# A change to a kernel

A Trainium2 kernel in Tile. Each change is traced through the code before it is run; then its result is given, and at the end why.

## The inputs

From the reference program:

~~~python
D_MODEL = 1024
BATCH = 1
SEQ = 1024
DEPTH = 2
MIX_WIDTH = D_MODEL
PLE_DIM = 256
QBLOCK = 128
EPS = 1e-6
W_A = MIX_WIDTH // 4
POOL_WINDOWS = (2, 4, 8, 16)
N_POOL_GROUPS = 4
POOL_GC = W_A // N_POOL_GROUPS
W_B = MIX_WIDTH - W_A
DV_B = 128
H_B = W_B // DV_B
DK_B = DV_B // 2
B_ROT = DK_B // 4
ROPE_THETA = 500000.0
W_C = MIX_WIDTH // 2
DV_C = 128
H_C = W_C // DV_C
D_NOPE = 128
D_ROPE = 64
DQK_C = D_NOPE + D_ROPE
Q_LORA = 256
KV_LORA = 128
MLA_THETA = 10000.0
W_D = MIX_WIDTH - W_C
DK_D = 128
DV_D = 128
H_D = W_D // DV_D
CONV_K = 4
CHUNK = 64
CONV_CH = H_D * (2 * DK_D + DV_D)
EVEN_WIDTHS = (W_A, W_A, 2 * H_B * DK_B, 2 * H_B * DK_B, H_B * DV_B, W_B)
ODD_WIDTHS = (Q_LORA, KV_LORA, D_ROPE, W_C, CONV_CH, H_D, H_D, W_D)
kernel_name = "hybrid_pool_diffattn_mla_gdn_trunk"
~~~

The reference program's inputs, by name, type and shape:

~~~text
x: float32 [1, 1024, 1024]
p: float32 [2, 1, 1024, 256]
positions: int32 [1, 1024]
norm_g: float32 [2, 1024]
ple_w_gate: float32 [2, 1024, 1024]
ple_w_proj: float32 [2, 256, 1024]
ev_w_in: float32 [1, 1024, 3584]
ev_pool_w: float32 [1, 4, 64, 64]
ev_pool_scale: float32 [1, 256]
ev_q_norm: float32 [1, 64]
ev_k_norm: float32 [1, 64]
ev_lambda: float32 [1, 4, 64]
ev_subln: float32 [1, 128]
ev_w_out: float32 [1, 1024, 1024]
od_w_in: float32 [1, 1024, 3016]
od_q_a_norm: float32 [1, 256]
od_w_uq: float32 [1, 256, 768]
od_kv_a_norm: float32 [1, 128]
od_w_ukv: float32 [1, 128, 1024]
od_q_norm: float32 [1, 192]
od_k_norm: float32 [1, 192]
od_conv_w: float32 [1, 4, 1536]
od_a_log: float32 [1, 4]
od_dt_bias: float32 [1, 4]
od_o_norm: float32 [1, 128]
od_w_out: float32 [1, 1024, 1024]
~~~

## The kernel

This version passes the check below. Parts that the changes do not touch are left out, as marked.

~~~python
import math
from contextlib import ExitStack
import numpy as np
import concourse.bass as bass
import concourse.tile as tile
from concourse import mybir
from concourse._compat import with_exitstack
F32 = mybir.dt.float32
F32R = mybir.dt.float32r
I32 = mybir.dt.int32
AF = mybir.ActivationFunctionType
ALU = mybir.AluOpType
AX = mybir.AxisListType
PSUM = bass.MemoryType.PSUM
DRAM = bass.MemoryType.DRAM
EPS = 1e-6
NEG = -1e30
P = 128
T_ = 1024
D = 1024
NT = T_ // P
KC = D // P
C_ID, C_MASK, C_ONE, C_LE, C_GT, C_INVF, C_ICNT, C_IW = 0, 128, 640, 768, 896, 1024, 1064, 1096
C_END = 1098
LAM_INIT = 0.8 - 0.6 * math.exp(0.0)
BANKS = dict(acc=2, s=2, tr=1, o=1, x=2)
WINDOWS = (2, 4, 8, 16)
ROOT = (8.0 / 3) ** 4
# ... lines 29 to 37 left out
    f32 = np.power(np.float32(10000.0), -np.arange(32, dtype=np.float32) * np.float32(2.0 / 64))
    c[:, C_INVF:C_INVF + 40] = np.concatenate([f8, f32])[None, :]
    for b in range(2):
        for p in range(P):
            w = WINDOWS[2 * b + p // 64]
            c[p, C_ICNT + 16 * b:C_ICNT + 16 * b + 16] = 1.0 / np.minimum(np.arange(16) + 1, w)
            c[p, C_IW + b] = 1.0 / w
    return c
@with_exitstack
def trunk_kernel(ctx, tc, a, out, layers=2):
    nc = tc.nc
    v, s, g, pe, dma = nc.vector, nc.scalar, nc.gpsimd, nc.tensor, nc.sync
    cp = ctx.enter_context(tc.tile_pool(name="const", bufs=1))
    wp = ctx.enter_context(tc.tile_pool(name="weights", bufs=9))
    pp = ctx.enter_context(tc.tile_pool(name="psum", bufs=2, space=PSUM))
    dp = ctx.enter_context(tc.tile_pool(name="scratch", bufs=1, space=DRAM))
    uid = [0]
    pools = {}
    def nm(p):
        uid[0] += 1
        return f"{p}{uid[0]}"
    def open_pool(name, side="left"):
        st = ExitStack()
        p = st.enter_context(tc.tile_pool(name=name, bufs=1, side=side, reuse_waits="tile"))
        return st, p
    def T(tag, bufs, shape=(512,), dt=F32, pool=None, parts=P):
        return (pool or pools["y"]).tile([parts, *shape], dt, tag=tag, bufs=bufs, name=nm(tag))
    def S(tag, n, bufs=4):
        return pools["sm"].tile([P, n], F32, tag="s_" + tag, bufs=bufs, name=nm(tag))
    def bank(tag):
        return pp.tile([P, 512], F32, tag=tag, bufs=BANKS[tag], name=nm(tag))
    def xt():
        return T("x", 32, dt=F32R, pool=pools["x"])
    cst = cp.tile([P, C_END], F32, name="cst")
    ident = cst[:, C_ID:C_ID + P]
    ones = cst[:, C_ONE:C_ONE + P]
    LE, GT = cst[:, C_LE:C_LE + P], cst[:, C_GT:C_GT + P]
    def vec(pool, name, ap, n):
        t = pool.tile([P, n], F32, name=name)
        dma.dma_start(t, ap)
        return t
    def row(pool, name, ap, n):
        t = pool.tile([P, n], F32, name=name)
        dma.dma_start(t, ap.partition_broadcast(P))
        return t
    def rsqrt(x, n, tag):
        y, t = S(tag + "y", n), S("newton", 16, 2)[:, 0:n]
        v.tensor_scalar(y.bitcast(I32), x.bitcast(I32), -0.5, 1597463007.0, ALU.mult, ALU.add)
        for c in (1.0, 9.0 / 64):
            v.tensor_tensor(out=t, in0=y, in1=y, op=ALU.mult)
            v.scalar_tensor_tensor(out=t, in0=t, scalar=c, in1=x, op0=ALU.mult, op1=ALU.mult)
            v.scalar_tensor_tensor(out=t, in0=t, scalar=-10.0 / 3, in1=t, op0=ALU.add, op1=ALU.mult)
            v.scalar_tensor_tensor(out=y, in0=t, scalar=5.0, in1=y, op0=ALU.add, op1=ALU.mult)
        return y
    def mean_rsqrt(ss, n, width, tag):
        m = S(tag + "m", n, 2)
        v.tensor_scalar(m, ss, ROOT / width, ROOT * EPS, ALU.mult, ALU.add)
        return rsqrt(m, n, tag)
    def copy(i, out_, in_):
        if i % 2 == 0:
            s.copy(out_, in_)
        else:
            v.tensor_copy(out_, in_)
    def split(hi, lo, src, scale=None):
        if scale is None:
            s.copy(hi, src)
            v.tensor_tensor(out=lo, in0=src, in1=hi.bitcast(F32), op=ALU.subtract)
        else:
            s.activation(hi, src, AF.Identity, scale=scale)
            v.scalar_tensor_tensor(out=lo, in0=src, scalar=scale, in1=hi.bitcast(F32),
                                   op0=ALU.mult, op1=ALU.subtract)
    def mm3(ps, lh, ll, rh, rl, first, last):
        pe.matmul(ps, lh, rh, start=first, stop=False)
        pe.matmul(ps, lh, rl, start=False, stop=False)
        pe.matmul(ps, ll, rh, start=False, stop=last)
    def stage(src):
        raw = wp.tile([P, 512], F32, tag="raw", bufs=4, name=nm("raw"))
        dma.dma_start(raw, src)
        return raw
    def wload(ap, c0, n, nk=KC, row=0):
        res = []
        for k in range(row, row + nk):
            raw = wp.tile([P, 512], F32, tag="raw", bufs=4, name=nm("raw"))[:, :n]
            hi = wp.tile([P, 512], F32R, tag="hi", name=nm("wh"))[:, :n]
            lo = wp.tile([P, 512], F32R, tag="lo", name=nm("wl"))[:, :n]
            dma.dma_start(raw, ap[k * P:(k + 1) * P, c0:c0 + n])
            split(hi, lo, raw)
            res.append((hi, lo))
        return res
    def proj_tok(act, w, t, n, ps):
        h, c = divmod(t, 4)
        sl = slice(c * P, c * P + P)
        for k in range(len(w)):
            xh, xl = act[k][h]
            mm3(ps[:, :n], xh[:, sl], xl[:, sl], w[k][0][:, :n], w[k][1][:, :n], k == 0, k == len(w) - 1)
    def proj_T(act, w, j, h, ps, order=None):
        sl = slice(j * P, j * P + P)
        ks = order or list(range(len(w)))
        for i, k in enumerate(ks):
            xh, xl = act[k][h]
            mm3(ps, w[k][0][:, sl], w[k][1][:, sl], xh, xl, i == 0, i == len(ks) - 1)
    def token_rstd(sums):
        ps = bank("o")
        for c in range(4):
            pe.matmul(ps[:, c:c + 1], sums[:, c * P:(c + 1) * P], ones[:, 0:1], start=True, stop=True)
        return mean_rsqrt(ps[:, 0:4], 4, D, "tok")
    def token_row(dst, cols, dg):
        v.tensor_tensor(out=dg.rearrange("p (c d) -> p c d", c=4), in0=ident.unsqueeze(1).to_broadcast([P, 4, P]),
                        in1=cols.unsqueeze(2).to_broadcast([P, 4, P]), op=ALU.mult)
        ps = bank("o")
        pe.matmul(ps, ones, dg, start=True, stop=True)
        s.copy(dst, ps)
    def rope_tables(pool, lo, n, tmp, tab=None):
        ct, st = [(tab or pool.tile)([P, NT, 2 * n], F32, name=nm(i)) for i in ("cos", "sin")]
        acc = st.rearrange("p t n -> p (t n)")[:, 0:NT * n]
        fr = ct.rearrange("p t n -> p (t n)")[:, 0:NT * n]
        ang, part, ti = tmp(F32), tmp(F32), tmp(I32)
# ... lines 155 to 178 left out
        for half in range(2):
# ... lines 180 to 182 left out
        return ct, st
    def rope(eng, x, tmp, ct, st, groups, n):
        nt = x.shape[1]
        def tb(t, lo, hi):
            return t[:, :, lo:hi].unsqueeze(2).to_broadcast([P, nt, groups, hi - lo])
        eng.tensor_tensor(out=tmp[:, :, :, 0:n], in0=x[:, :, :, n:2 * n], in1=tb(st, 0, n), op=ALU.mult)
        eng.tensor_tensor(out=tmp[:, :, :, n:2 * n], in0=x[:, :, :, 0:n], in1=tb(st, n, 2 * n), op=ALU.mult)
        eng.tensor_tensor(out=x, in0=x, in1=tb(ct, 0, 2 * n), op=ALU.mult)
        eng.tensor_tensor(out=x, in0=x, in1=tmp, op=ALU.add)
    def softmax_rows(mms, w, scale, m):
# ... lines 193 to 206 left out
        return pm, sums
    def attend(pm, nblk, vals, ps, banks=("tr",)):
        def product(c, pt):
            for blk in range(4 * c, min(4 * c + 4, nblk)):
                pe.matmul(ps, pt[:, (blk % 4) * P:(blk % 4 + 1) * P], vals(blk), start=blk == 0, stop=blk == nblk - 1)
        last = None
# ... lines 213 to 223 left out
    def scratch(n):
        return [[dp.tile([P, 512], F32, name=f"{n}_{k}_{h}") for h in range(2)] for k in range(KC)]
    cat = [scratch("cat0"), scratch("cat1")]
    ple = [scratch("ple0"), scratch("ple1")]
    res1 = scratch("res1")
    rstd = [cp.tile([P, NT], F32, name=f"rstd{i}") for i in range(2)]
    hrstd = [cp.tile([P, NT], F32, name=f"hrstd{i}") for i in range(2)]
    def set_rstd(layer, h, r):
        v.tensor_copy(rstd[layer][:, 4 * h:4 * h + 4], r)
        v.tensor_scalar(hrstd[layer][:, 4 * h:4 * h + 4], r, 0.5, None, ALU.mult)
# ... lines 234 to 236 left out
    PW, PBUFS = [T_ + 16], {0: 2, 1: 1}
# ... lines 238 to 243 left out
    npos = cp.tile([P, 48], F32, name="npos")
    ps = bank("tr")
# ... lines 246 to 252 left out
    def load_x(h, k, sums):
        raw = slots[h][k]
        dma.dma_start(raw, a["xT"][k * P:(k + 1) * P, h * 512:(h + 1) * 512])
        hi, lo = xt(), xt()
        split(hi, lo, raw, ng[:, k:k + 1])
        hn[k][h] = (hi, lo)
        if k == 0:
            s.activation(sums, raw, AF.Square)
        else:
            sq = T("z", 2)
            s.activation(sq, raw, AF.Square)
            v.tensor_tensor(out=sums, in0=sums, in1=sq, op=ALU.add)
    def finish_x(h, sums):
        set_rstd(0, h, token_rstd(sums))
        token_row(rrow[h], rstd[0][:, 4 * h:4 * h + 4], T("sq", 3))
    L = T_ + 16
# ... lines 269 to 271 left out
    def pool_in(ps, j, h):
        if j < 2:
            v.tensor_tensor(out=px[j][:, 16 + 512 * h:528 + 512 * h], in0=ps, in1=rrow[h], op=ALU.mult)
            return
        ag, th = pg[2 * (j - 2) + h], T("z", 2)
        v.tensor_tensor(out=ag, in0=ps, in1=rrow[h], op=ALU.mult)
        s.activation(th, ag, AF.Tanh, scale=0.5)
        v.scalar_tensor_tensor(out=ag, in0=th, scalar=1.0, in1=ag, op0=ALU.add, op1=ALU.mult)
# ... lines 280 to 309 left out
    neglam = yp.tile([P, 1], F32, name="neglam")
# ... lines 311 to 317 left out
    grow = yp.tile([P, 2, 16], F32, name="grow")
    gcol = yp.tile([P, 2], F32, name="gcol")
    v.memset(gcol, 1.0)
    cosq, sinq = [[yp.tile([P, NT, 16], F32, name=nm(n)) for _ in range(2)] for n in ("cosq", "sinq")]
    for j, n in enumerate(("ev_q_norm", "ev_k_norm")):
        dma.dma_start(grow[:, j, :], a[n].rearrange("o d -> (o d)")[0:16].partition_broadcast(P))
        for lo in (0, 64):
# ... lines 325 to 334 left out
    pw = yp.tile([P, 2, P], F32, name="pw")
# ... lines 336 to 341 left out
        def shift_add(dst, src, sh, lo):
            g.tensor_tensor(out=dst[lo:P, sh:L], in0=src[lo:P, sh:L], in1=src[lo:P, 0:L - sh], op=ALU.add)
            g.memset(dst[lo:P, 0:sh], 0.0)
# ... lines 345 to 361 left out
    def even_proj(hd, st):
# ... lines 363 to 394 left out
        def transposes(h):
            Q, K = T("Q", 3, (4, 512), F32R), T("K", 4, (2, 512), F32R)
# ... lines 397 to 418 left out
        transposes(0)
        yield
        products(3)
        norms(1)
        yield
        transposes(1)
        yield
    def even_attn(hd, st):
        o, ss, fac, prob = [None] * 2, [None] * 2, {}, {}
        def scores(i):
            h, c = divmod(i, 4)
            if c == 0:
                o[h], ss[h] = T("o", 2), S("oss", 4)
            w = (i + 1) * P
            qs = slice(c * P, c * P + P)
            pr = []
            for m in range(2):
                def mms(cc, n, ps, m=m):
                    q, k = st["Q"][h], st["K"][cc]
                    pe.matmul(ps[:, 0:n], q[:, m, qs], k[:, m, 0:n], start=True, stop=False)
                    pe.matmul(ps[:, 0:n], q[:, 2 + m, qs], k[:, m, 0:n], start=False, stop=True)
                pr.append(softmax_rows(mms, w, 0.125, m))
            (p0, s0), (p1, s1) = pr
            r0, r1, cc = S("r0", 1), S("r1", 1), S("cc", 1)
            v.reciprocal(r1, s1)
            v.reciprocal(r0, s0)
            v.tensor_scalar(cc, r1, s0, neglam, ALU.mult, ALU.mult)
            v.scalar_tensor_tensor(out=p0[:, 0:w], in0=p1[:, 0:w], scalar=cc, in1=p0[:, 0:w], op0=ALU.mult, op1=ALU.add)
            fac[i], prob[i] = r0, p0
        def values(i):
            h, c = divmod(i, 4)
            qs = slice(c * P, c * P + P)
            po = bank("o")[:, 0:P]
            attend(prob[i], i + 1, lambda blk: st["V"][blk // 4][:, (blk % 4) * P:(blk % 4 + 1) * P], po, ("tr", "x"))
            s.activation(o[h][:, qs], po, AF.Identity, scale=fac[i])
            s.activation(T("th", 2, (P,)), o[h][:, qs], AF.Square, accum_out=ss[h][:, c:c + 1])
            if c < 3:
                return
            r = mean_rsqrt(ss[h], 4, 128, "on")
            v.tensor_tensor(out=r, in0=r, in1=hrstd[0][:, 4 * h:4 * h + 4], op=ALU.mult)
            for c in range(4):
                qs = slice(c * P, c * P + P)
                v.scalar_tensor_tensor(out=o[h][:, qs], in0=o[h][:, qs], scalar=r[:, c:c + 1], in1=st["G"][h][:, qs],
                                       op0=ALU.mult, op1=ALU.mult)
        def finish(h):
            tr = bank("tr")
            for c in range(4):
                qs = slice(c * P, c * P + P)
                pe.transpose(tr[:, qs], o[h][:, qs], ident)
            ct = T("sq", 3)
            s.activation(ct, tr, AF.Identity, scale=subln)
            dma.dma_start(cat[0][2 + hd][h], ct)
        for i in range(NT):
            scores(i)
            if i:
                values(i - 1)
            if i == 6:
                finish(0)
            yield
        values(NT - 1)
        yield
        finish(1)
        yield
    def ple_proj(layer, slot, outs):
        pT = [[None, None] for _ in range(2)]
        for h in range(2):
            for k in range(2):
                hi, lo = slot(), slot()
                split(hi, lo, stage(a["pT"][layer, k * P:(k + 1) * P, h * 512:(h + 1) * 512]))
                pT[k][h] = (hi, lo)
        yield
        for gq in range(2):
            w = wload(a["ple_w_proj"][layer], 512 * gq, 512, nk=2)
            for j in range(4):
                for h in range(2):
                    ps, t = bank("acc"), outs()
                    proj_T(pT, w, j, h, ps)
                    copy(h * (1 - layer), t, ps)
                    dma.dma_start(ple[layer][4 * gq + j][h], t)
                yield
    def fresh():
        return dict(Q=[], K=[], V=[], G=[])
    def step(*gens):
        for it in gens:
            next(it, None)
    st = fresh()
    ahead = even_proj(0, st)
    step(ahead)
    even_pool(0)
    step(ahead)
    even_pool(1)
    step(ahead, ahead)
    done = iter(())
    for hd in range(6):
# ... lines 513 to 516 left out
        else:
            ahead = ple_proj(0, xt, lambda: T("z", 2, (2, 512))[:, 0])
        step(at, at, ahead, late, done, at, at, ahead, at, at, ahead, at, ahead, at, at)
        done = at
    step(done)
    step(*[ahead] * 32)
    ystack.close()
    def out_stage(layer, w_out, res, nxt, beside=None):
        stk, pools["y"] = open_pool(f"out{layer}")
        pools["sm"] = pools["y"] if layer == 0 else gp
        ca = [[None, None] for _ in range(KC)]
        order = [0, 1, 2, 3, 4, 5, 6, 7] if layer == 0 else [4, 5, 6, 7, 0, 1, 2, 3]
        def load_cat(h):
            for k in order:
                hi, lo = xt(), xt()
                split(hi, lo, stage(cat[layer][k][h]))
                ca[k][h] = (hi, lo)
        load_cat(0)
        hp = [[None, None] for _ in range(KC)]
        for gq in range(2):
            w = wload(w_out, 512 * gq, 512)
            for h in range(2):
                if gq == 0 and h == 1:
                    load_cat(1)
                for j in range(4):
                    ps = bank("acc")
                    proj_T(ca, w, j, h, ps, order)
                    jj = 4 * gq + j
                    hi, lo = [T(f"hp{h}", 16, dt=F32R) for _ in range(2)]
                    t, r = T("t", 2), T("ld", 2)
                    dma.dma_start(r, res[jj][h])
                    v.tensor_tensor(out=t, in0=ps, in1=r, op=ALU.add)
                    split(hi, lo, t)
                    hp[jj][h] = (hi, lo)
                if beside and gq == h == 0:
                    beside()
# ... lines 553 to 555 left out
        for gq in range(2):
# ... lines 557 to 585 left out
    def dram_blocks(ap):
        return [[ap[k * P:(k + 1) * P, h * 512:(h + 1) * 512] for h in range(2)] for k in range(KC)]
    outb = dram_blocks(out)
    gstack, gp = open_pool("gdn")
    tab1 = []
    def tables():
        tab1.extend(rope_tables(gp, 8, 32, lambda dt: T("u" if dt == I32 else "th", 2, dt=dt)[:, 0:256]))
# ... lines 593 to 598 left out
    H = 4
    w_in = a["od_w_in"]
    pools["sm"] = gp
    istack, ip = open_pool("inproj")
    pools["y"] = ip
    bstack, bp = open_pool("beside", "right")
    def dscr(n, shape=(512,)):
        return dp.tile([P, *shape], F32, name=n)
    gates = [[dscr(f"gate_{i}_{h}", (4, 512)) for h in range(2)] for i in range(2)]
    qkv = [dscr(f"qkv_{h}", (4, H, 512)) for h in range(2)]
    gsc = {n: [[dscr(f"g{n}_{d}_{h}") for h in range(2)] for d in range(H)] for n in ("q", "kw", "kd", "vb", "L", "QK")}
    xinv = dscr("xinv", (1024,))
    def c3(t):
        return t.rearrange("p (c d) -> p c d", c=4)
    def bc(cols):
        return cols.unsqueeze(2).to_broadcast([P, 4, P])
    latg = ip.tile([P, 384], F32, name="latg")
    dma.dma_start(latg[:, 0:256], a["od_q_a_norm"].rearrange("o d -> (o d)").partition_broadcast(P))
    dma.dma_start(latg[:, 256:384], a["od_kv_a_norm"].rearrange("o d -> (o d)").partition_broadcast(P))
    kr = ip.tile([P, NT, 64], F32, name="kr")
    sskr = ip.tile([P, NT], F32, name="sskr")
    dba = ip.tile([P, NT, 8], F32, name="dba")
    gq = row(ip, "gq", a["od_q_norm"].rearrange("o d -> (o d)"), 192)
    gk = row(ip, "gk", a["od_k_norm"].rearrange("o d -> (o d)"), 192)
    cw = ip.tile([P, 12, 4], F32, name="cw")
    for j in range(4):
        dma.dma_start(cw[:, :, j], a["od_conv_w"][j].rearrange("(b p) -> p b", p=P))
    onorm = vec(gp, "onorm", a["od_o_norm"].rearrange("o d -> d o"), 1)
    alog = row(ip, "alog", a["od_a_log"].rearrange("o d -> (o d)"), 4)
    dtb = row(ip, "dtb", a["od_dt_bias"].rearrange("o d -> (o d)"), 4)
    rrow1 = [ip.tile([P, 512], F32, name=f"rrow1_{h}") for h in range(2)]
    la = [[None, None] for _ in range(3)]
    def latent(w, h):
        lat = [(T("z4", 3, (T_ + 4,), F32R) if h == 0 else T("w4", 3, (T_,), F32R)) for _ in range(3)]
        for k in range(3):
            la[k][h] = (lat[k][:, 0:512], lat[k][:, 512:1024])
        for c in range(4):
            t = 4 * h + c
            cc = slice(c * P, c * P + P)
            ps = bank("acc")
            proj_tok(hn1, w, t, 456, ps)
            z, sq = T("gz", 2, pool=bp), T("nx", 2, (1024,), pool=bp)
            s.activation(z[:, 0:456], ps[:, 0:456], AF.Identity, scale=rstd[1][:, t:t + 1])
            ss, m = S("lss", 2), S("lm", 2)
            s.activation(sq[:, 0:256], z[:, 0:256], AF.Square, accum_out=ss[:, 0:1])
            s.activation(sq[:, 256:384], z[:, 256:384], AF.Square, accum_out=ss[:, 1:2])
            s.activation(sq[:, 384:448], z[:, 384:448], AF.Square, accum_out=sskr[:, t:t + 1])
            g.tensor_tensor(out=kr[:, t, :], in0=z[:, 384:448], in1=gk[:, 128:192], op=ALU.mult)
            g.tensor_copy(dba[:, t, :], z[:, 448:456])
            v.tensor_scalar(m[:, 0:1], ss[:, 0:1], ROOT / 256, ROOT * EPS, ALU.mult, ALU.add)
            v.tensor_scalar(m[:, 1:2], ss[:, 1:2], ROOT / 128, ROOT * EPS, ALU.mult, ALU.add)
            r = rsqrt(m, 2, "lat")
            for i, q in ((0, slice(0, 256)), (1, slice(256, 384))):
                v.scalar_tensor_tensor(out=z[:, q], in0=z[:, q], scalar=r[:, i:i + 1], in1=latg[:, q], op0=ALU.mult, op1=ALU.mult)
            tr = bank("tr")
            for k in range(3):
                pe.transpose(tr[:, k * P:(k + 1) * P], z[:, k * P:(k + 1) * P], ident)
            for k in range(3):
                hi, lo = la[k][h]
                split(hi[:, cc], lo[:, cc], tr[:, k * P:(k + 1) * P])
        token_row(rrow1[h], rstd[1][:, 4 * h:4 * h + 4], T("nx", 2, (1024,), pool=bp)[:, 0:512])
    def latent_weights():
        his = [T(n, 3, dt=F32R) for n in ("cq", "ck", "cv") for _ in range(2)]
        los = [T("sp", 4, dt=F32R) for _ in range(4)] + [T("nx", 2, (1024,), F32R, pool=bp) for _ in range(2)]
        res = []
        for hp in range(2):
            for ap, k, c0, n in ((a["od_w_uq"], 0, 384 * hp, 384), (a["od_w_uq"], 1, 384 * hp, 384), (a["od_w_ukv"], 0, 512 * hp, 512)):
                raw = wp.tile([P, 512], F32, tag="raw", bufs=4, name=nm("raw"))[:, :n]
                dma.dma_start(raw, ap[k * P:(k + 1) * P, c0:c0 + n])
                hi, lo = his[len(res)][:, 0:n], los[len(res)][:, 0:n]
                split(hi, lo, raw)
                res.append((hi, lo))
        return [(res[0:2], res[2:3]), (res[3:5], res[5:6])]
    def mla_qkv(we, h):
        for c in range(4):
            t = 4 * h + c
            for hp in range(2):
                wq, wk = we[hp]
                pq, pk = bank("s"), bank("x")
                proj_tok(la[0:2], wq, t, 384, pq)
                proj_tok(la[2:3], wk, t, 512, pk)
                ss, sq = S("qss", 4), T("sqj", 1, (192,))
                for j in range(2):
                    s.activation(sq, pq[:, 192 * j:192 * j + 192], AF.Square, accum_out=ss[:, j:j + 1])
                    s.activation(sq[:, 0:P], pk[:, P * j:P * j + P], AF.Square, accum_out=ss[:, 2 + j:3 + j])
                v.tensor_scalar(ss[:, 2:4], ss[:, 2:4], sskr[:, t:t + 1], None, ALU.add)
                r = mean_rsqrt(ss, 4, 192, "mla")
                zz = T("zz", 2, (2, 512))
                for j in range(2):
                    v.scalar_tensor_tensor(out=zz[:, j, 128:320], in0=pq[:, 192 * j:192 * j + 192], scalar=r[:, j:j + 1], in1=gq,
                                           op0=ALU.mult, op1=ALU.mult)
                    v.scalar_tensor_tensor(out=zz[:, j, 0:128], in0=pk[:, P * j:P * j + P], scalar=r[:, 2 + j:3 + j],
                                           in1=gk[:, 0:P], op0=ALU.mult, op1=ALU.mult)
                s.copy(zz[:, :, 384:512], pk[:, 256:512].rearrange("p (j d) -> p j d", j=2))
                x, rt = zz[:, :, 256:320], T("rt", 2, (2, 64))
                def tb(tab, lo, hi):
                    return tab[:, t:t + 1, lo:hi].to_broadcast([P, 2, hi - lo])
                g.tensor_tensor(out=rt[:, :, 0:32], in0=x[:, :, 32:64], in1=tb(sin1, 0, 32), op=ALU.mult)
                g.tensor_tensor(out=rt[:, :, 32:64], in0=x[:, :, 0:32], in1=tb(sin1, 32, 64), op=ALU.mult)
                g.tensor_tensor(out=x, in0=x, in1=tb(cos1, 0, 64), op=ALU.mult)
                g.tensor_tensor(out=x, in0=x, in1=rt, op=ALU.add)
                g.tensor_tensor(out=zz[:, :, 320:384], in0=kr[:, t:t + 1, :].to_broadcast([P, 2, 64]),
                                in1=r[:, 2:4].unsqueeze(2).to_broadcast([P, 2, 64]), op=ALU.mult)
                dma.dma_start(qkv[h][:, c, 2 * hp:2 * hp + 2, :], zz)
                yield
    beta, gd = gp.tile([P, H, NT], F32, name="beta"), gp.tile([P, H, NT], F32, name="gd")
    egc, egr, egl = [gp.tile([P, H * NT], F32, name=n) for n in ("egc", "egr", "egl")]
    qscale = gp.tile([P, H * NT], F32, name="qscale")
    def decay():
        db = dba[:, :, 0:4].rearrange("p t h -> p h t")
        da = dba[:, :, 4:8].rearrange("p t h -> p h t")
        xs, e, den, s2, ser = [ip.tile([P, H, NT], F32, name=f"g_{n}") for n in ("x", "e", "den", "s2", "ser")]
        s.activation(beta, db, AF.Tanh, scale=0.5)
        v.tensor_scalar(beta, beta, 0.5, 0.5, ALU.mult, ALU.add)
        v.tensor_tensor(out=xs, in0=da, in1=dtb.unsqueeze(2).to_broadcast([P, H, NT]), op=ALU.add)
        v.tensor_scalar(e, xs, -1.0, None, ALU.mult)
        v.tensor_tensor(out=e, in0=e, in1=xs, op=ALU.min)
        s.activation(e, e, AF.Exp)
        v.tensor_scalar(den, e, 2.0, None, ALU.add)
        v.reciprocal(den, den)
        v.tensor_tensor(out=e, in0=e, in1=den, op=ALU.mult)
        v.tensor_tensor(out=s2, in0=e, in1=e, op=ALU.mult)
        v.memset(ser, 1.0 / 19)
        for n in range(17, 0, -2):
            v.tensor_tensor(out=ser, in0=ser, in1=s2, op=ALU.mult)
            v.tensor_scalar(ser, ser, 1.0 / n, None, ALU.add)
        v.scalar_tensor_tensor(out=ser, in0=ser, scalar=2.0, in1=e, op0=ALU.mult, op1=ALU.mult)
        v.scalar_tensor_tensor(out=ser, in0=xs, scalar=0.0, in1=ser, op0=ALU.max, op1=ALU.add)
        ea = S("ea", 4)
        s.activation(ea, alog, AF.Exp)
        v.tensor_scalar(ea, ea, -1.0, None, ALU.mult)
        v.tensor_tensor(out=gd, in0=ser, in1=ea.unsqueeze(2).to_broadcast([P, H, NT]), op=ALU.mult)
        for m, dst in ((LE, egc), (GT, egr), (ones, egl)):
            ps = bank("o")
            pe.matmul(ps[:, 0:32], m, gd.rearrange("p h t -> p (h t)"), start=True, stop=True)
            s.activation(dst, ps[:, 0:32], AF.Exp)
    def conv_half(w, zps, outs, hd, h):
        for j in range(3):
            b = 3 * hd + j
            if h == 0:
                zps.append(T("z4", 3, (T_ + 4,)))
                g.memset(zps[j][:, 0:3], 0.0)
            zp = zps[j]
            ps = bank("acc")
            proj_T(hn1, w, j, h, ps)
            v.tensor_tensor(out=zp[:, 3 + 512 * h:515 + 512 * h], in0=ps, in1=rrow1[h], op=ALU.mult)
            o, th = T(("cq", "ck", "cv")[j], 3), T("gz", 2, pool=bp)
            s.activation(o, zp[:, 512 * h:512 * h + 512], AF.Identity, scale=cw[:, b, 0:1])
            for tap in range(1, 4):
                v.scalar_tensor_tensor(out=o, in0=zp[:, 512 * h + tap:512 * h + tap + 512], scalar=cw[:, b, tap:tap + 1],
                                       in1=o, op0=ALU.mult, op1=ALU.add)
            s.activation(th, o, AF.Tanh, scale=0.5)
            v.scalar_tensor_tensor(out=o, in0=th, scalar=1.0, in1=o, op0=ALU.add, op1=ALU.mult)
            outs.append(o)
            if j == 0:
                dma.dma_start(gsc["q"][hd][h], o)
            yield
    def gate_proj(i):
        w = wload(w_in, 456 + 1536 + 512 * i, 512)
        for t in range(NT):
            ps = bank("acc")
            proj_tok(hn1, w, t, 512, ps)
            th, z = T("gz", 2, pool=bp), wp.tile([P, 512], F32, tag="raw", bufs=4, name=nm("gate"))
            s.activation(th, ps, AF.Tanh, scale=hrstd[1][:, t:t + 1])
            s.activation(z, ps, AF.Identity, scale=hrstd[1][:, t:t + 1])
            v.scalar_tensor_tensor(out=th, in0=th, scalar=1.0, in1=z, op0=ALU.add, op1=ALU.mult)
            dma.dma_start(gates[i][t // 4][:, t % 4, :], th)
            yield
    def gdn_prep(hd, h, q, k, vT):
        cs = slice(hd * NT + 4 * h, hd * NT + 4 * h + 4)
        bh = beta[:, hd, 4 * h:4 * h + 4]
        kt, qt, m = bank("x"), bank("x"), S("gm", 8)
        for i, (dst, src) in enumerate(((kt, k), (qt, q))):
            for c in range(4):
                pe.transpose(dst[:, c * P:(c + 1) * P], src[:, c * P:(c + 1) * P], ident)
            for c in range(4):
                s.activation(T("sqj", 1, (192,))[:, 0:P], dst[:, c * P:(c + 1) * P], AF.Square, accum_out=m[:, 4 * i + c:4 * i + c + 1])
        gg = T("w4", 3, (T_,))
        gs, ge = gg[:, 0:512], gg[:, 512:1024]
        g.tensor_tensor(out=c3(gs), in0=GT.unsqueeze(1).to_broadcast([P, 4, P]), in1=bc(gd[:, hd, 4 * h:4 * h + 4]), op=ALU.mult)
        ps = bank("x")
        for c in range(4):
            pe.matmul(ps[:, c * P:(c + 1) * P], gs[:, c * P:(c + 1) * P], LE, start=True, stop=True)
        s.activation(ge, ps, AF.Exp)
        for dst, cmp in ((gs, ALU.is_gt), (ge, ALU.is_ge)):
            g.affine_select(out=c3(dst), in_=c3(ge), pattern=[[0, 4], [1, P]], compare_op=cmp, fill=0.0, base=0,
                            channel_multiplier=-1)
        v.tensor_scalar(m, m, ROOT, 4 * ROOT * EPS, ALU.mult, ALU.add)
        r = rsqrt(m, 8, "gdn")
        rk = r[:, 0:4]
        w0, w2, hn_ = [S(n, 4) for n in ("gw0", "gw2", "ghn")]
        v.tensor_tensor(out=w0, in0=rk, in1=rk, op=ALU.mult)
        v.tensor_tensor(out=w0, in0=w0, in1=bh, op=ALU.mult)
        v.tensor_tensor(out=w2, in0=w0, in1=egr[:, cs], op=ALU.mult)
        v.scalar_tensor_tensor(out=hn_, in0=m[:, 0:4], scalar=0.5 / ROOT, in1=rk, op0=ALU.mult, op1=ALU.mult)
        v.tensor_scalar(qscale[:, cs], r[:, 4:8], 128.0 ** -0.5, None, ALU.mult)
        yield
        kw, kd, vb, QK, L = [T("sp", 4) for _ in range(5)]
        for dst, col, n in ((kw, egc[:, cs], "kw"), (kd, w2, "kd")):
            v.tensor_tensor(out=c3(dst), in0=c3(kt), in1=bc(col), op=ALU.mult)
            dma.dma_start(gsc[n][hd][h], dst)
        tr = bank("x")
        for c in range(4):
            pe.transpose(tr[:, c * P:(c + 1) * P], vT[:, c * P:(c + 1) * P], ident)
        v.tensor_tensor(out=c3(vb), in0=c3(tr), in1=bc(hn_), op=ALU.mult)
        dma.dma_start(gsc["vb"][hd][h], vb)
        yield
        for n, dst, mul, gam in (("L", L, k, gs), ("QK", QK, q, ge)):
            ps = bank("x")
            for c in range(4):
                cc = slice(c * P, c * P + P)
                pe.matmul(ps[:, cc], k[:, cc], mul[:, cc], start=True, stop=True)
            for c in range(4):
                cc = slice(c * P, c * P + P)
                v.scalar_tensor_tensor(out=dst[:, cc], in0=ps[:, cc], scalar=w0[:, c:c + 1], in1=gam[:, cc],
                                       op0=ALU.mult, op1=ALU.mult)
            dma.dma_start(gsc[n][hd][h], dst)
        block_load(nt, hd, h)
        yield
    def block_rows(hd, h, b):
        p = 16 * (2 * hd + h) + 4 * b
        return slice(p, p + 4)
    def block_load(N, hd, h):
        for b in range(4):
            q = slice(32 * b, 32 * b + 32)
            dma.dma_start(N[block_rows(hd, h, b)].rearrange("c (j i) -> c j i", j=32),
                          c3(gsc["L"][hd][h])[q, :, q].rearrange("j c i -> c j i"))
    def block_solve(nt):
        xf = T("nx", 2, (1024,), pool=bp)
        N, X = [t.rearrange("p (j i) -> p j i", j=32) for t in (nt, xf)]
        tm = T("tm", 1, (256,), pool=bp)
        g.memset(xf, 0.0)
        g.memset(xf[:, 0:1024:33], 1.0)
        for j in range(31):
            nr, ncol = j + 1, 31 - j
            t = tm[:, 0:nr * ncol].rearrange("p (a i) -> p a i", a=nr)
            v.tensor_tensor(out=t, in0=X[:, 0:nr, j:j + 1].to_broadcast([P, nr, ncol]),
                            in1=N[:, j:j + 1, j + 1:32].to_broadcast([P, nr, ncol]), op=ALU.mult)
            v.tensor_tensor(out=X[:, 0:nr, j + 1:32], in0=X[:, 0:nr, j + 1:32], in1=t, op=ALU.subtract)
        dma.dma_start(xinv, xf)
    def G(tag, bufs, shape=(512,)):
        return T(tag, bufs, shape, pool=pools["scan"])
    def gdn_solve(hd, h):
        L, U = G("L", 2), G("U", 2)
# ... lines 843 to 853 left out
        UB = c3(wk[64:96, 0:128])
# ... lines 855 to 860 left out
        ps = bank("acc")
# ... lines 862 to 876 left out
        ps = bank("acc")
# ... lines 878 to 894 left out
    def gdn_load(pair, h, st):
        for hd in pair:
            vb, kw = gdn_solve(hd, h)
            kd, QK, q = G("kd", 3), G("QK", 3), G("q", 3)
            for t, src in ((kd, gsc["kd"][hd][h]), (QK, gsc["QK"][hd][h]), (q, gsc["q"][hd][h])):
                dma.dma_start(t, src)
            st[hd] = (vb, kw, kd, QK, q)
            yield
    def gdn_half(pair, h, st):
        for hd in pair:
            st[hd] = (*st[hd], G("od", 2))
        for c in range(4):
            yield
            cc = slice(c * P, c * P + P)
            for hd in pair:
                vb, kw, kd, QK, q, od = st[hd]
                n = hd * NT + 4 * h + c
                Sm = state[hd]
                p1 = bank("x")
# ... lines 914 to 916 left out
                else:
                    pe.matmul(p1[:, 0:P], kw[:, cc], Sm, start=True, stop=True)
                    pe.matmul(p1[:, P:2 * P], q[:, cc], Sm, start=True, stop=True)
                    vn, t1 = G("vn", 2, (P,)), G("t1", 2, (P,))
                    v.tensor_tensor(out=vn, in0=vb[:, cc], in1=p1[:, 0:P], op=ALU.subtract)
                    s.activation(t1, p1[:, P:2 * P], AF.Identity, scale=egc[:, n:n + 1])
                pe.matmul(p2[:, P:2 * P], kd[:, cc], vn, start=True, stop=True)
                pe.matmul(p2[:, 0:P], QK[:, cc], vn, start=True, stop=True)
                S2 = G(f"S{hd % 2}", 2, (P,))
                if Sm is None:
                    v.tensor_copy(S2, p2[:, P:2 * P])
                    s.copy(od[:, cc], p2[:, 0:P])
                else:
                    v.scalar_tensor_tensor(out=S2, in0=Sm, scalar=egl[:, n:n + 1], in1=p2[:, P:2 * P], op0=ALU.mult, op1=ALU.add)
                    v.tensor_tensor(out=od[:, cc], in0=t1, in1=p2[:, 0:P], op=ALU.add)
                state[hd] = S2
        yield
        for hd in pair:
            od = st[hd][-1]
            qs = qscale[:, hd * NT + 4 * h:hd * NT + 4 * h + 4]
            gt_ = G("gt", 2)
            dma.dma_start(c3(gt_), gates[1][h][:, :, hd * P:(hd + 1) * P])
            ss, m = S("sss", 4), S("sm", 4)
            for c in range(4):
                cc = slice(c * P, c * P + P)
                s.activation(G("t1", 2, (P,)), od[:, cc], AF.Square, accum_out=ss[:, c:c + 1])
            v.tensor_tensor(out=m, in0=qs, in1=qs, op=ALU.mult)
            v.tensor_tensor(out=m, in0=m, in1=ss, op=ALU.mult)
            r = mean_rsqrt(m, 4, 128, "sn")
            v.tensor_tensor(out=r, in0=r, in1=qs, op=ALU.mult)
            tr = bank("x")
            for c in range(4):
                cc = slice(c * P, c * P + P)
                v.scalar_tensor_tensor(out=od[:, cc], in0=od[:, cc], scalar=r[:, c:c + 1], in1=gt_[:, cc], op0=ALU.mult, op1=ALU.mult)
                pe.transpose(tr[:, cc], od[:, cc], ident)
            ct = G("ct", 2)
            s.activation(ct, tr, AF.Identity, scale=onorm)
            dma.dma_start(cat[1][4 + hd][h], ct)
    def mla_prep(hd, st, banks=("acc",)):
        nb = 0
        for h in range(2):
            z = T("z", 1, (4, 384), pool=mp)
            Q, K, V = T("Q", 3, (3, 512), F32R, mp), T("K", 3, (4, 512), F32R, mp), T("V", 4, pool=mp)
            for n, t in (("Q", Q), ("K", K), ("V", V)):
                st[n].append(t)
            dma.dma_start(z, qkv[h][:, :, hd, 0:384])
            dma.dma_start(c3(V), qkv[h][:, :, hd, 384:512])
            yield
            rot = [wp.tile([P, 512], F32R, tag=n, name=nm("rot")) for n in ("hi", "lo")]
            for lo, hi_, lo_ in ((2 * P, *rot), (0, K[:, 2], K[:, 3]), (P, Q[:, 1], Q[:, 2])):
                ps = bank(banks[nb % len(banks)])
                nb += 1
                for c in range(4):
                    pe.transpose(ps[:, c * P:(c + 1) * P], z[:, c, lo:lo + P], ident)
                split(hi_, lo_, ps)
            for i, t in enumerate(rot):
                dma.dma_start(Q[64 * i:64 * i + 64, 0].bitcast(F32), t[0:64].bitcast(F32))
                for q in (slice(0, 64), slice(64, P)):
                    dma.dma_start(K[q, i].bitcast(F32), t[64:128].bitcast(F32))
            yield
    def mla_attn(hd, st):
        gate, og, fac, prob = [None] * 2, [None] * 2, {}, {}
        def scores(i):
            h, c = divmod(i, 4)
            if c == 0:
                gate[h], og[h] = T("gt", 2), T("og", 2)
                dma.dma_start(c3(gate[h]), gates[0][h][:, :, hd * P:(hd + 1) * P])
            qs = slice(c * P, c * P + P)
            def mms(cc, n, ps):
                q, k = st["Q"][h], st["K"][cc]
                pe.matmul(ps[:, 0:n], q[:, 1, qs], k[:, 2, 0:n], start=True, stop=False)
                pe.matmul(ps[:, 0:n], q[:, 1, qs], k[:, 3, 0:n], start=False, stop=False)
                pe.matmul(ps[:, 0:n], q[:, 2, qs], k[:, 2, 0:n], start=False, stop=False)
                pe.matmul(ps[:, 0:n], q[:, 0, qs], k[:, 0, 0:n], start=False, stop=False)
                pe.matmul(ps[:, 0:n], q[:, 0, qs], k[:, 1, 0:n], start=False, stop=True)
            pm, s0 = softmax_rows(mms, (i + 1) * P, 192.0 ** -0.5, i % 2)
            r0 = S("r0", 1)
            v.reciprocal(r0, s0)
            fac[i], prob[i] = r0, pm
        def values(i):
            h, c = divmod(i, 4)
            qs = slice(c * P, c * P + P)
            po = bank("o")[:, 0:P]
            attend(prob[i], i + 1, lambda blk: st["V"][blk // 4][:, (blk % 4) * P:(blk % 4 + 1) * P], po,
                   ("tr", "x") if hd == H - 1 else ("tr",))
            v.scalar_tensor_tensor(out=og[h][:, qs], in0=po, scalar=fac[i], in1=gate[h][:, qs], op0=ALU.mult, op1=ALU.mult)
            if c < 3:
                return
            tr = bank("tr")
            for c in range(4):
                qs = slice(c * P, c * P + P)
                pe.transpose(tr[:, qs], og[h][:, qs], ident)
            ct = T("ct", 1)
            s.copy(ct, tr)
            dma.dma_start(cat[1][hd][h], ct)
        for i in range(NT):
            scores(i)
            if i:
                values(i - 1)
            yield
        values(NT - 1)
        yield
    w = wload(w_in, 0, 456)
    for h in range(2):
        latent(w, h)
    krt = T("gz", 2, pool=bp).rearrange("p (t o d) -> p t o d", o=1, d=64)
    rope(g, kr.unsqueeze(2), krt, cos1, sin1, 1, 32)
    decay()
    we = latent_weights()
    def both():
        for h in range(2):
            yield from mla_qkv(we, h)
    qkvs, gp0, gp1 = both(), gate_proj(0), gate_proj(1)
    for _ in range(NT):
        step(qkvs, gp0, qkvs)
    step(gp0)
    nt = T("nx", 2, (1024,), pool=bp)
    prep = iter(())
    for hd in range(H):
        w, zps = wload(w_in, 456 + 384 * hd, 384), []
        for h in range(2):
            outs = []
            cv = conv_half(w, zps, outs, hd, h)
            step(cv, prep, cv, prep, cv, prep, prep)
            prep = gdn_prep(hd, h, *outs)
    step(gp1, prep, gp1, prep, gp1, prep, prep)
    istack.close()
    istack, mp = open_pool("mla")
    fstack, fp = open_pool("embed")
    fill = ple_proj(1, lambda: T("pT", 8, dt=F32R, pool=fp), lambda: wp.tile([P, 512], F32, tag="raw", bufs=4, name=nm("ple")))
    step(fill)
    block_solve(nt)
    PW[0], PBUFS[1] = T_, 1
    PBUFS[0] = 2
    st = dict(Q=[], K=[], V=[])
    ahead = mla_prep(0, st, ("s", "x"))
    step(ahead, gp1, gp1, ahead, gp1, ahead, gp1, ahead, gp1)
    bstack.close()
    xstack.close()
    sstack, pools["scan"] = open_pool("scan", "right")
    def gdn():
        parts = [(pair, h, {}) for pair in ((0, 1), (2, 3)) for h in range(2)]
        yield from gdn_load(*parts[0])
        for n, part in enumerate(parts):
            ahead = gdn_load(*parts[n + 1]) if n < 3 else iter(())
            for i, _ in enumerate(gdn_half(*part)):
                if i in (1, 3):
                    step(ahead)
                yield
        sstack.close()
    rec = gdn()
    step(*[fill] * 8)
    fstack.close()
    astack, pools["y"] = open_pool("attn")
    for hd in range(H):
# ... lines 1072 to 1087 left out
def _turn_parts():
    import decimal
    decimal.getcontext().prec = 60
    x = 1 / (2 * decimal.Decimal("3.14159265358979323846264338327950288419716939937510582097494"))
    parts = []
    for _ in range(4):
        f = float(x)
        e = math.frexp(f)[1]
        q = math.floor(f * 2.0 ** (16 - e)) * 2.0 ** (e - 16)
        parts.append(q)
        x -= decimal.Decimal(q)
    return parts
TURN_PARTS = _turn_parts()
# ... lines 1101 to 1115 left out
        for part in range(3):
# ... lines 1117 to 1128 left out
def kernel(**inputs):
# ... lines 1130 to 1134 left out
    for name, arr in layout(inputs).items():
        arrays[f"in_{name}"] = arr
        args[name] = nc.dram_tensor(f"in_{name}", arr.shape, mybir.dt.from_np(arr.dtype), kind="ExternalInput").ap()
    out = nc.dram_tensor("out_T", (D, T_), F32, kind="ExternalOutput").ap()
# ... lines 1139 to 1143 left out
~~~

## The check

Each version is built for the chip and then run in the instruction-level simulator with its race detector on. The run must end, and the outputs must be finite and agree with the reference within bounds. A version can fail by a data race, a semaphore race, a deadlock, NaN or inf, wrong values, a read of memory that it has not written, or a refusal by the build. The simulator fills memory that was never written with NaN and refuses most reads of bytes that still belong to an earlier tile. Tile gives a tile its slot at its first write; tiles of one tag take their slots in the order in which the code first writes them, while other ready work may be reordered; a deadlock over slots is found when the kernel is built.

## Change 1, to the kernel above

~~~diff
--- before.py
+++ after.py
@@ -47,6 +47,7 @@
 def trunk_kernel(ctx, tc, a, out, layers=2):
     nc = tc.nc
     v, s, g, pe, dma = nc.vector, nc.scalar, nc.gpsimd, nc.tensor, nc.sync
+    put = nc.scalar
     cp = ctx.enter_context(tc.tile_pool(name="const", bufs=1))
     wp = ctx.enter_context(tc.tile_pool(name="weights", bufs=9))
     pp = ctx.enter_context(tc.tile_pool(name="psum", bufs=2, space=PSUM))
@@ -467,7 +468,7 @@
                 pe.transpose(tr[:, qs], o[h][:, qs], ident)
             ct = T("sq", 3)
             s.activation(ct, tr, AF.Identity, scale=subln)
-            dma.dma_start(cat[0][2 + hd][h], ct)
+            put.dma_start(cat[0][2 + hd][h], ct)
         for i in range(NT):
             scores(i)
             if i:
@@ -480,22 +481,29 @@
         finish(1)
         yield
     def ple_proj(layer, slot, outs):
-        pT = [[None, None] for _ in range(2)]
-        for h in range(2):
+        def half(h):
+            res = []
             for k in range(2):
                 hi, lo = slot(), slot()
                 split(hi, lo, stage(a["pT"][layer, k * P:(k + 1) * P, h * 512:(h + 1) * 512]))
-                pT[k][h] = (hi, lo)
-        yield
-        for gq in range(2):
-            w = wload(a["ple_w_proj"][layer], 512 * gq, 512, nk=2)
-            for j in range(4):
-                for h in range(2):
-                    ps, t = bank("acc"), outs()
-                    proj_T(pT, w, j, h, ps)
-                    copy(h * (1 - layer), t, ps)
-                    dma.dma_start(ple[layer][4 * gq + j][h], t)
-                yield
+                res.append(((hi, lo),) * 2)
+            return res
+        pT = half(0)
+        w = []
+        yield
+        for h in range(2):
+            for j in range(8):
+                if h == 0 and j % 4 == 0:
+                    w.append(wload(a["ple_w_proj"][layer], 128 * j, 512, nk=2))
+                if h == 0 and j == 4:
+                    nxt = half(1)
+                ps, t = bank("acc"), outs()
+                proj_T(pT, w[j // 4], j % 4, h, ps)
+                s.copy(t, ps)
+                put.dma_start(ple[layer][j][h], t)
+                if j % 2:
+                    yield
+            pT = nxt
     def fresh():
         return dict(Q=[], K=[], V=[], G=[])
     def step(*gens):
@@ -672,17 +680,21 @@
     def mla_qkv(we, h):
         for c in range(4):
             t = 4 * h + c
+            ss, sq, pqk = S("qss", 8), T("sqj", 1, (192,)), []
             for hp in range(2):
                 wq, wk = we[hp]
-                pq, pk = bank("s"), bank("x")
+                pq, pk = [bank(n) for n in (("s", "x"), ("s", "x"), ("tr", "o"))[(2 * t + hp) % 3]]
+                pqk.append((pq, pk))
                 proj_tok(la[0:2], wq, t, 384, pq)
                 proj_tok(la[2:3], wk, t, 512, pk)
-                ss, sq = S("qss", 4), T("sqj", 1, (192,))
                 for j in range(2):
-                    s.activation(sq, pq[:, 192 * j:192 * j + 192], AF.Square, accum_out=ss[:, j:j + 1])
-                    s.activation(sq[:, 0:P], pk[:, P * j:P * j + P], AF.Square, accum_out=ss[:, 2 + j:3 + j])
-                v.tensor_scalar(ss[:, 2:4], ss[:, 2:4], sskr[:, t:t + 1], None, ALU.add)
-                r = mean_rsqrt(ss, 4, 192, "mla")
+                    n = 4 * hp + j
+                    s.activation(sq, pq[:, 192 * j:192 * j + 192], AF.Square, accum_out=ss[:, n:n + 1])
+                    s.activation(sq[:, 0:P], pk[:, P * j:P * j + P], AF.Square, accum_out=ss[:, n + 2:n + 3])
+                v.tensor_scalar(ss[:, 4 * hp + 2:4 * hp + 4], ss[:, 4 * hp + 2:4 * hp + 4], sskr[:, t:t + 1], None, ALU.add)
+            rr = mean_rsqrt(ss, 8, 192, "mla")
+            for hp in range(2):
+                (pq, pk), r = pqk[hp], rr[:, 4 * hp:4 * hp + 4]
                 zz = T("zz", 2, (2, 512))
                 for j in range(2):
                     v.scalar_tensor_tensor(out=zz[:, j, 128:320], in0=pq[:, 192 * j:192 * j + 192], scalar=r[:, j:j + 1], in1=gq,
@@ -704,6 +716,9 @@
     beta, gd = gp.tile([P, H, NT], F32, name="beta"), gp.tile([P, H, NT], F32, name="gd")
     egc, egr, egl = [gp.tile([P, H * NT], F32, name=n) for n in ("egc", "egr", "egl")]
     qscale = gp.tile([P, H * NT], F32, name="qscale")
+    gdp = [gp.tile([P, H, NT], F32R, name=n) for n in ("gdh", "gdl")]
+    GTr = ip.tile([P, P], F32R, name="GTr")
+    s.copy(GTr, GT)
     def decay():
         db = dba[:, :, 0:4].rearrange("p t h -> p h t")
         da = dba[:, :, 4:8].rearrange("p t h -> p h t")
@@ -732,6 +747,7 @@
             ps = bank("o")
             pe.matmul(ps[:, 0:32], m, gd.rearrange("p h t -> p (h t)"), start=True, stop=True)
             s.activation(dst, ps[:, 0:32], AF.Exp)
+        split(*gdp, gd)
     def conv_half(w, zps, outs, hd, h):
         for j in range(3):
             b = 3 * hd + j
@@ -754,7 +770,9 @@
                 dma.dma_start(gsc["q"][hd][h], o)
             yield
     def gate_proj(i):
-        w = wload(w_in, 456 + 1536 + 512 * i, 512)
+        w, last = wload(w_in, 456 + 1536 + 512 * i, 512), None
+        def store(t, th):
+            put.dma_start(gates[i][t // 4][:, t % 4, :], th)
         for t in range(NT):
             ps = bank("acc")
             proj_tok(hn1, w, t, 512, ps)
@@ -762,7 +780,11 @@
             s.activation(th, ps, AF.Tanh, scale=hrstd[1][:, t:t + 1])
             s.activation(z, ps, AF.Identity, scale=hrstd[1][:, t:t + 1])
             v.scalar_tensor_tensor(out=th, in0=th, scalar=1.0, in1=z, op0=ALU.add, op1=ALU.mult)
-            dma.dma_start(gates[i][t // 4][:, t % 4, :], th)
+            if last:
+                store(*last)
+            last = t, th
+            if t == NT - 1:
+                store(*last)
             yield
     def gdn_prep(hd, h, q, k, vT):
         cs = slice(hd * NT + 4 * h, hd * NT + 4 * h + 4)
@@ -773,12 +795,14 @@
                 pe.transpose(dst[:, c * P:(c + 1) * P], src[:, c * P:(c + 1) * P], ident)
             for c in range(4):
                 s.activation(T("sqj", 1, (192,))[:, 0:P], dst[:, c * P:(c + 1) * P], AF.Square, accum_out=m[:, 4 * i + c:4 * i + c + 1])
+        gg, ps = T("w4", 3, (T_,), F32R), bank("x")
+        for i, part in enumerate(gdp):
+            gi = gg[:, 512 * i:512 * i + 512]
+            g.tensor_tensor(out=c3(gi), in0=LE.unsqueeze(1).to_broadcast([P, 4, P]),
+                            in1=bc(part[:, hd, 4 * h:4 * h + 4].bitcast(F32)), op=ALU.mult)
+            pe.matmul(ps, GTr, gi, start=i == 0, stop=i == 1)
         gg = T("w4", 3, (T_,))
         gs, ge = gg[:, 0:512], gg[:, 512:1024]
-        g.tensor_tensor(out=c3(gs), in0=GT.unsqueeze(1).to_broadcast([P, 4, P]), in1=bc(gd[:, hd, 4 * h:4 * h + 4]), op=ALU.mult)
-        ps = bank("x")
-        for c in range(4):
-            pe.matmul(ps[:, c * P:(c + 1) * P], gs[:, c * P:(c + 1) * P], LE, start=True, stop=True)
         s.activation(ge, ps, AF.Exp)
         for dst, cmp in ((gs, ALU.is_gt), (ge, ALU.is_ge)):
             g.affine_select(out=c3(dst), in_=c3(ge), pattern=[[0, 4], [1, P]], compare_op=cmp, fill=0.0, base=0,
@@ -951,7 +975,7 @@
                 pe.transpose(tr[:, cc], od[:, cc], ident)
             ct = G("ct", 2)
             s.activation(ct, tr, AF.Identity, scale=onorm)
-            dma.dma_start(cat[1][4 + hd][h], ct)
+            put.dma_start(cat[1][4 + hd][h], ct)
     def mla_prep(hd, st, banks=("acc",)):
         nb = 0
         for h in range(2):
@@ -962,7 +986,7 @@
             dma.dma_start(z, qkv[h][:, :, hd, 0:384])
             dma.dma_start(c3(V), qkv[h][:, :, hd, 384:512])
             yield
-            rot = [wp.tile([P, 512], F32R, tag=n, name=nm("rot")) for n in ("hi", "lo")]
+            rot = [T("rot", 2, dt=F32R, pool=mp) for _ in range(2)]
             for lo, hi_, lo_ in ((2 * P, *rot), (0, K[:, 2], K[:, 3]), (P, Q[:, 1], Q[:, 2])):
                 ps = bank(banks[nb % len(banks)])
                 nb += 1
@@ -1008,7 +1032,7 @@
                 pe.transpose(tr[:, qs], og[h][:, qs], ident)
             ct = T("ct", 1)
             s.copy(ct, tr)
-            dma.dma_start(cat[1][hd][h], ct)
+            put.dma_start(cat[1][hd][h], ct)
         for i in range(NT):
             scores(i)
             if i:
@@ -1043,7 +1067,7 @@
     istack.close()
     istack, mp = open_pool("mla")
     fstack, fp = open_pool("embed")
-    fill = ple_proj(1, lambda: T("pT", 8, dt=F32R, pool=fp), lambda: wp.tile([P, 512], F32, tag="raw", bufs=4, name=nm("ple")))
+    fill = ple_proj(1, lambda: T("pT", 6, dt=F32R, pool=fp), lambda: wp.tile([P, 512], F32, tag="raw", bufs=4, name=nm("ple")))
     step(fill)
     block_solve(nt)
     PW[0], PBUFS[1] = T_, 1
~~~

### Trace

**Step 1. The hunks in order.**
- `put = nc.scalar` is a new DMA issuer. It is used for `cat[0]`, `ple`, `gates`, `cat[1][4+hd]` and `cat[1][hd]`.
- `ple_proj`: `half(h)` stages one half. Loops are now h outside, j inside, with weights in a list `w`, evacuation by `s.copy`, and tags `raw`, `hi`, `lo`, `acc`.
- `mla_qkv`: one `ss` of 8 columns per t, PSUM pairs from (s,x),(s,x),(tr,o), one `mean_rsqrt` of 8.
- New `gdp` (gp, F32R, two [P,H,NT]) and `GTr` (ip, F32R [P,P]), with `split(*gdp, gd)` in `decay`.
- `gate_proj`: store delayed one trip, tag `gz`.
- `gdn_prep`: extra `w4` tile, two 512-column matmuls into one `x` bank.
- `mla_prep`: `rot` moves from `hi`/`lo` to `mp`, bufs 2.
- Tag `pT` goes from 8 to 6 bufs.

**Step 2. Scalar-issued DMAs.** The Trainium skill's DMA page makes SP and ACT both HWDGE, with plain copies legal. All sources are F32 and all destinations F32 DRAM tiles, so nothing casts. That page also says that two queues give no completion order, so each later read needs a semaphore. The stores and the reads (`stage(cat[...])`, the `gates[1][h]` load) both go through tiles of `dp`, and the destinations are declared `dp.tile`. Tile records the access and emits the wait on the DMA's completion. The source tiles are likewise released only after the DMA.

**Step 3. `ple_proj` indexing.** `half(0)` returns two entries ((hi,lo),(hi,lo)), so `act[k][h]` works for either h. Weights: j=0 loads columns 0..511 and j=4 loads 128*4 = 512..1023. `w[j // 4]` with `j % 4` at j=5 uses w[1], slice 128..255, that is column 640 = 5*128, stored at `ple[layer][5][h]`. That is correct. At h=1, `pT` is `nxt`, which was assigned at h=0, j=4, before use. Yields: 1 + 4 per h = 9, as before. For layer 1, `step(fill)` plus `*[fill] * 8` reaches the yield after j=7 of h=1, so every store is written before `fstack.close()`.

**Step 4. Does `pT` with 6 slots deadlock?** `half(0)` takes four. `half(1)` at j=4 wants four more. Tiles 5 and 6 (k=0) fit. Tile 7 needs one of tiles 1 to 4 released, and their last readers are the h=0 matmuls of j=4..7, written after `nxt = half(1)`. Do those matmuls depend on tile 7? They read `pT` of half 0 and w[1], whose wload stands before `half(1)`. Their output `t` is a `raw` tile. The `raw` of h=1, k=1 has already had its first write by DMA, so tag order is satisfied. It holds one of 4 slots while three rotate for j=4..7. The evacuating `s.copy(t, ps)` is ready while `s.copy(hi, raw)` of tile 7 is not, and Tile may put ready work first. After j=7 of h=0, tiles 1 to 4 are released, tiles 7 and 8 are written, and h=1 follows. No cycle forms.

**Step 5. Weight slots with `w` kept.** `hi` and `lo` have 9 each, and w[0] and w[1] together hold 4 of each until w[0] is last read at h=1, j=3. In layer 1 the preceding holder is `gp1` with 8. Its eight trips are 3 in the first step list and 5 in the second, all written before `fill` resumes. In layer 0 the list `step(*[ahead] * 32)` ends the generator before `out_stage` asks for 8. Layer 0's `xt` asks for 4 then 4 rather than 8 at once, so its demand on `x` and `raw` at the first step is smaller.

**Step 6. `mla_qkv` banks.** (2t+hp)%3 gives, for t=0: (s,x),(s,x); t=1: (tr,o),(s,x); t=2: (s,x),(tr,o); t=3: as t=0; t=7: 14%3=2, 15%3=0, (tr,o),(s,x). Within one t at most two `s`, two `x`, one `tr` and one `o` are live, against bufs 2,2,1,1. The readers of t's banks are all written before t+1's first write. `gate_proj`, interleaved with it, uses only `acc`. The last `tr` and `o` of `latent` and `decay` are finished earlier in the code.

**Step 7. `mla_qkv` statistics.** Are all eight columns written before the mean? n=4hp+j writes 0,1,4,5 and n+2 writes 2,3,6,7. The `sskr` add touches 2:4 and 6:8. The slice `rr[:, 4hp:4hp+4]` gives r[j] for q and r[2+j] for k, as the unchanged lines expect. `newton` has 16 columns, so n=8 fits. `sq` is rewritten only by ScalarE and read by nobody.

**Step 8. `gate_proj` delay.** At t=0 no store happens and `last` = 0. At t=1 the second `gz` slot is written, then store(0). At t=2 the slot of 0 is needed and store(0) precedes it. At t=7, store(6) then store(7). Does another `gz` user fall between? `gp0` ends in the eight-trip loop, before `conv_half`. `gp1` starts after the last `conv_half`, and `gdn_prep`, `block_solve` and `mla_prep` use no `gz`. Its last trip precedes `bstack.close()`.

**Step 9. The decay matrix.** Before: out[i, j] in block c = sum_p GT[p,i]·gd[p,c]·LE[p,j]. After: lhsT `GTr` and rhs `gi`[p,(c,j)] = LE[p,j]·part[p,c] give the same sum. The two parts add to gd within fp32r's split. The group is start on i=0 and stop on i=1, in one bank of 512 fp32, the limit in the Trainium skill's PSUM page. With the whole bank covered both times, the second adds everywhere. `GTr` is 0/1, so its rounding is exact, and `LE` times a part is exact too. Both operands are F32R. GpSimd reads and writes SBUF only.

**Step 10. Who writes the new names?** `gdh` and `gdl` come from `split` in `decay()`, called before any `gdn_prep`. `GTr` comes from `s.copy(GTr, GT)` just after its allocation. It lives in `ip`, closed after the step list that exhausts the last `prep`. Both halves of the F32R `gg` are written before their matmul.

**Step 11. `w4` and `x` in `gdn_prep`.** The tag `w4` has 3 slots. The latent h=1 tiles have their last reads in `mla_qkv`, written earlier. Each prep takes two, the first free after its matmul. Four `prep` steps exhaust three yields before the next prep begins. In `x`, `kt` stays live and `ps` takes `qt`'s slot. The `qt` squares are written before `ps`'s matmul, so this does not wait on later work except through `kt`, which it does not need.

**Step 12. `rot` in `mp`.** Two tiles per h on 2 slots. h=1's first split waits for h=0's DMA reads, written earlier, so it closes. Space: `rot` adds 2*2048 = 4096 bytes and `pT` gives back 4096 while `embed` is open. In the `attn` phase the 4096 stay, and that total cannot be formed because softmax_rows, gdn_solve and others are partly left out. `GTr` adds 512 bytes and `gdp` 256.

**Step 13. Weighing.** No printed line yields a race, an unwritten read or a wrong index. The riskiest new access is the first write of `pT` tile 7. It is closed because the wload of w[1] precedes `nxt = half(1)` and the h=0 matmuls need nothing from that half. Remaining doubt is the 4 KiB in the attention phase and the scheduler at the `pT`/`raw` junction. The forecast is that the version will pass.

Verdict before the run: it passes the check (chance of passing: 81 in 100).

### Result

The version passed the check. It also gave the right result on a Trainium2 chip.

## Why change 1 passed

A near version produced NaN or inf:

~~~text
NonfiniteError: gate_1_1_7623 has 16384 nan elements, 25%
~~~

From that version to this one:

~~~diff
--- before.py
+++ after.py
@@ -784,6 +784,7 @@
                 store(*last)
             last = t, th
+            if t == NT - 1:
+                store(*last)
             yield
-        store(*last)
     def gdn_prep(hd, h, q, k, vT):
         cs = slice(hd * NT + 4 * h, hd * NT + 4 * h + 4)
~~~

The place most easily broken is the delayed store in `gate_proj(1)`. A generator runs only as far as its resumes take it. `gp1` is resumed 3 times in `step(gp1, prep, gp1, prep, gp1, prep, prep)` and 5 times in `step(ahead, gp1, gp1, ahead, gp1, ahead, gp1, ahead, gp1)`, 8 in all. The eighth stops at the `yield` of t = 7, and nothing resumes it again.

This version places `if t == NT - 1: store(*last)` before that yield, so token tile 7 reaches `gates[1][1][:, 3, :]`. The near version had `store(*last)` after the loop, where only a ninth resume would arrive.

The message fits: gate 1, half 1. A load of `gates[1][h][:, :, hd * P:(hd + 1) * P]` covers 128 * 4 * 128 = 65536 elements, of which c = 3 is 16384, or 25%. That this load raised the error is likely, since the message names the buffer and a count, not the instruction. `gp0` does get a ninth resume, from `step(gp0)`, after its eight in the loop, which fits only `gate_1_1` being named.

The rule comes from the code (how a Python generator resumes); the stated check that unwritten memory holds NaN explains the symptom.

The trace in hindsight. The forecast was right. Steps 5 and 8 together carry the deciding facts: step 5 counts the resumes of `gp1` as 3 and 5, and step 8 has "At t=7, store(6) then store(7)". The trace never joined them into the point that the eighth resume is the last, so that a store after the final yield would be lost. Step 13 instead named `pT` tile 7 as the riskiest access. The pass settles the doubts left in steps 12 and 13: the 4096 bytes of `rot` in the attention phase, a sum that rested on left-out lines, and the `pT`/`raw` junction, which built without deadlock. The chip run also gave the right result.

To carry over. When a generator's store is delayed by one trip, count the resumes its callers give it, and check that the final store stands before the last yield those resumes reach.
